# A change to a kernel

A Trainium2 kernel in Tile. Each change is traced through the code before it is run; then its result is given, and at the end why.

## The inputs

From the reference program:

~~~python
D_MODEL = 1024
BATCH = 1
SEQ = 256
DEPTH = 2
GRID_W = 64
CTX_LEN = 256
HEAD_DIM = 64
A_HEADS = 6
A_KV_HEADS = 2
WINDOW = 128
B_HEADS = 4
NA_ROWS = 8
NA_COLS = 16
C_HEADS = 6
C_KV_HEADS = 2
MIX_WIDTH = (A_HEADS + B_HEADS + C_HEADS) * HEAD_DIM
Q_BLOCK = 128
ROPE_BASE = 10000.0
N_EXPERTS = 16
N_EXPERT_GROUPS = 4
TOP_K = 2
D_EXPERT = 512
EXPERT_BLOCK = 512
N_MOD = 6
LN_EPS = 1e-6
QK_EPS = 1e-6
NEG_INF = -1e30
DEEPNORM_ALPHA = (2 * DEPTH) ** 0.25
DEEPNORM_BETA = (8 * DEPTH) ** -0.25
PROJ_SIZES = (A_HEADS * HEAD_DIM, A_KV_HEADS * HEAD_DIM, A_KV_HEADS * HEAD_DIM,
              B_HEADS * HEAD_DIM, B_HEADS * HEAD_DIM, B_HEADS * HEAD_DIM,
              C_HEADS * HEAD_DIM, C_KV_HEADS * HEAD_DIM, C_KV_HEADS * HEAD_DIM)
PROJ_WIDTH = sum(PROJ_SIZES)
VALUE_SLOTS = (2, 5, 8)
kernel_name = 'hybrid_dit_parallel_heads_grouped_moe'
_drawn_inputs = setup_inputs
def setup_inputs(seed: int = 0) -> dict:
    key = jax.random.key(seed)
    ks = jax.random.split(key, 21)
    nrm = jax.random.normal
    f32 = jnp.float32
    col_scale = np.concatenate([np.full((s,), DEEPNORM_BETA if i in VALUE_SLOTS else 1.0, np.float32)
                                for i, s in enumerate(PROJ_SIZES)])
    return {
        'x': nrm(ks[0], (BATCH, SEQ, D_MODEL), f32),
        'c': nrm(ks[1], (BATCH, D_MODEL), f32),
        'ctx': nrm(ks[2], (BATCH, CTX_LEN, D_MODEL), f32),
        'c_ctx': nrm(ks[3], (D_MODEL,), f32),
        'w_in': nrm(ks[4], (DEPTH, D_MODEL, PROJ_WIDTH), f32) * (D_MODEL ** -0.5) * jnp.asarray(col_scale),
        'w_out': nrm(ks[5], (DEPTH, MIX_WIDTH, D_MODEL), f32) * (MIX_WIDTH ** -0.5 * DEEPNORM_BETA),
        'sink': 0.5 * nrm(ks[6], (DEPTH, A_HEADS), f32),
        'rpb': 0.1 * nrm(ks[7], (DEPTH, B_HEADS, 2 * NA_ROWS - 1, 2 * NA_COLS - 1), f32),
        'q_gain': 1.0 + 0.05 * nrm(ks[8], (DEPTH, HEAD_DIM), f32),
        'k_gain': 1.0 + 0.05 * nrm(ks[9], (DEPTH, HEAD_DIM), f32),
        'w_ada': nrm(ks[10], (DEPTH, D_MODEL, N_MOD * D_MODEL), f32) * (0.1 * D_MODEL ** -0.5),
        'b_ada': 0.01 * nrm(ks[11], (DEPTH, N_MOD * D_MODEL), f32),
        'ln1_g': 1.0 + 0.05 * nrm(ks[12], (DEPTH, D_MODEL), f32),
        'ln1_b': 0.01 * nrm(ks[13], (DEPTH, D_MODEL), f32),
        'ln2_g': 1.0 + 0.05 * nrm(ks[14], (DEPTH, D_MODEL), f32),
        'ln2_b': 0.01 * nrm(ks[15], (DEPTH, D_MODEL), f32),
        'w_router': nrm(ks[16], (D_MODEL, N_EXPERTS), f32) * (D_MODEL ** -0.5),
        'router_bias': 0.01 * nrm(ks[17], (N_EXPERTS,), f32),
        'w1': nrm(ks[18], (DEPTH, N_EXPERTS, D_MODEL, D_EXPERT), f32) * (D_MODEL ** -0.5),
        'w3': nrm(ks[19], (DEPTH, N_EXPERTS, D_MODEL, D_EXPERT), f32) * (D_MODEL ** -0.5),
        'w2': nrm(ks[20], (DEPTH, N_EXPERTS, D_EXPERT, D_MODEL), f32) * (D_EXPERT ** -0.5 * DEEPNORM_BETA),
    }
def setup_inputs(seed=0):
    import zlib
    import numpy as np
    out = dict(_drawn_inputs(seed))
    spreads = {}
    factors = {'sink': 38.277, 'rpb': 22.873, 'q_gain': 8.0, 'k_gain': 5.395}
    for name, (base, spread) in spreads.items():
        noise = np.random.default_rng([zlib.crc32(name.encode()), seed]).standard_normal(out[name].shape)
        drawn = base * np.exp(spread * noise) if base else spread * noise
        out[name] = jnp.asarray(drawn.astype(out[name].dtype))
    for name, factor in factors.items():
        out[name] = (out[name] * factor).astype(out[name].dtype)
    return out
~~~

## The kernel

This version passes the check below. Parts that the changes do not touch are left out, as marked.

~~~python
from contextlib import ExitStack
import numpy as np
import concourse.bass as bass
import concourse.tile as tile
from concourse import mybir
from concourse._compat import with_exitstack
F32 = mybir.dt.float32
F32R = mybir.dt.float32r
BF16 = mybir.dt.bfloat16
I32 = mybir.dt.int32
U32 = mybir.dt.uint32
AF = mybir.ActivationFunctionType
ALU = mybir.AluOpType
AX = mybir.AxisListType
PSUM = bass.MemoryType.PSUM
DRAM = bass.MemoryType.DRAM
P = 128
D = 1024
KT = 8
L = 2
NT_LAT = 2
GRID_W = 64
N_TOK = 512
HD = 64
NE = 16
DE = 512
CAP = (112, 64)
ALPHA = float((2 * L) ** 0.25)
EPS = 1e-6
NEG = -1e30
RPB_W = 127
BIG_TOK = 16384.0
RING_A = 3
ADA_EARLY = 2
RING_U = 4
RING_B = 3
DEPTH = 4
PACE = 8
A_ORDER = (0, 3, 1, 4, 2, 5)
CONSTS = {}
_off = 0
for _n, _w in (("ident", 128), ("bmask", 64), ("sel", 2), ("cosx", 128), ("sinx", 128), ("iota", 128),               ("ig", 4), ("ie", 16), ("aux", 4), ("tri", 128), ("maskA", 256), ("ones", 128)):
    if _n == "tri":
        N_KEEP = _off
    CONSTS[_n] = (_off, _w)
    _off += _w
N_CONST = _off
def const_blob():
    c = np.zeros((P, N_CONST), np.float32)
    def put(name, a):
        o, w = CONSTS[name]
        c[:, o:o + w] = a
# ... lines 53 to 56 left out
    m1 = np.where(i[None, :] >= i[:, None], 0.0, NEG)
# ... lines 58 to 68 left out
    put("ones", 1.0)
    put("aux", i[:, None] + P * np.arange(4)[None, :] - BIG_TOK)
    put("sel", (i[:, None] % 32 == np.arange(2)[None, :]).astype(np.float32))
    put("ig", np.arange(4))
# ... lines 73 to 75 left out
def layers(ctx: ExitStack, tc: tile.TileContext, x_in, x_ctx, c_in, w_in, w_out, w_ada, rows_in, lnv, sink, gains, rpbp,
           w_router, rbias, w1, w3, w2, consts, ln2c, bcol_in, out, dbg=None):
    nc = tc.nc
    V, S, G, T = nc.vector, nc.scalar, nc.gpsimd, nc.tensor
    def dump(name, ap):
        if dbg is not None and name in dbg:
            nc.sync.dma_start(dbg[name], ap)
    cpool = ctx.enter_context(tc.tile_pool(name="const", bufs=1))
    xpool = ctx.enter_context(tc.tile_pool(name="xs", bufs=1))
    ring = ctx.enter_context(tc.tile_pool(name="ring", bufs=RING_A))
    ringu = ctx.enter_context(tc.tile_pool(name="ringu", bufs=RING_U))
    wsp = ctx.enter_context(tc.tile_pool(name="wsp", bufs=3))
    sm = ctx.enter_context(tc.tile_pool(name="sm", bufs=6))
    dpool = ctx.enter_context(tc.tile_pool(name="dram", bufs=1, space=DRAM))
    cst = cpool.tile([P, N_KEEP], F32, name="cst")
    cT = cpool.tile([P, KT, 2], F32, name="cT")
    S.dma_start(cT, c_in)
    xs = xpool.tile([P, 4, D], F32, name="xs")
    nc.sync.dma_start(cst, consts[:, :N_KEEP])
    def cc(name):
        o, w = CONSTS[name]
        return cst[:, o:o + w]
# ... lines 98 to 100 left out
    cbf = cpool.tile([P, P + N_CONST - N_KEEP], BF16, name="cbf")
    G.tensor_copy(cbf[:, :P], ident)
    c2 = ringu.tile([P, 2048], F32, tag="wu", name="c2")[:, :N_CONST - N_KEEP]
    S.dma_start(c2, consts[:, N_KEEP:])
    G.tensor_copy(cbf[:, P:], c2)
    def cb(name):
        o, w = CONSTS[name]
        return cbf[:, P + o - N_KEEP:P + o - N_KEEP + w]
    identb = cbf[:, :P]
    identr = cpool.tile([P, P], F32R, name="identr")
# ... lines 111 to 113 left out
    sinkb = cpool.tile([P, L * 6], F32, name="sinkb")
    G.dma_start(sinkb, sink.partition_broadcast(P))
    nsink = cpool.tile([P, L * 6], F32, name="nsink")
    G.tensor_scalar(out=nsink, in0=sinkb, scalar1=-1.0, scalar2=None, op0=ALU.mult)
    gainb = cpool.tile([P, L, 4, HD], F32, name="gainb")
    G.dma_start(gainb.rearrange("p l f d -> p (l f d)"), gains.partition_broadcast(P))
    rbb = cpool.tile([P, NE], F32, name="rbb")
    G.dma_start(rbb, rbias.partition_broadcast(P))
    wr = cpool.tile([P, KT, NE], F32, name="wr")
    G.dma_start(wr, w_router)
    epsc = cpool.tile([P, 1], F32, name="epsc")
    V.memset(epsc, EPS)
    csil = cpool.tile([P, KT, 32], F32, name="csil")
    V.memset(csil, 0.0)
    S.activation(out=csil[:, :, 0:2], in_=cT, func=AF.Silu)
    lncol = cpool.tile([P, 2, KT], F32, name="lncol")
    G.dma_start(lncol, ln2c)
    zeros = cpool.tile([P, 128], F32, name="zeros")
    V.memset(zeros, 0.0)
    def zero_rows(a):
        n = a.shape[0] * a.shape[1] // (P * 128)
        return S.dma_start(a.rearrange("(p a) (b c) -> p (a b) c", p=P, c=128),
                           zeros[:, None, :].to_broadcast([P, n, 128]))
    def unit(src, pool=ring, tag="w"):
        t = pool.tile([P, 2048], F32, tag=tag, name="w")
        keep["unit"] = nc.sync.dma_start(t, src)
        return t
    def split_w(w, n=1024):
        h = wsp.tile([P, n], F32R, tag="wh", name="wh")
        lo = wsp.tile([P, n], F32R, tag="wl", name="wl")
        S.copy(h, w)
        V.tensor_tensor(out=lo, in0=w, in1=h.bitcast(F32), op=ALU.subtract)
        return h, lo
    def mm3(out_, ah, al, bh, bl, start, stop):
        T.matmul(out_, ah, bh, start=start, stop=False)
        T.matmul(out_, ah, bl, start=False, stop=False)
        T.matmul(out_, al, bh, start=False, stop=stop)
    def rsqrt(v, n):
        yi = sm.tile([P, n], I32, tag="rs_i", bufs=2, name="yi")
        V.tensor_scalar(out=yi, in0=v.bitcast(I32), scalar1=1, scalar2=None, op0=ALU.logical_shift_right)
        y = sm.tile([P, n], F32, tag="rs_y", bufs=2, name="y")
        V.tensor_scalar(out=y.bitcast(I32), in0=yi, scalar1=-1.0, scalar2=float(0x5F3759DF), op0=ALU.mult,
                        op1=ALU.add)
        for _ in range(3):
            a = sm.tile([P, n], F32, tag="rs_a", bufs=2, name="a")
            V.tensor_tensor(out=a, in0=y, in1=y, op=ALU.mult)
            b = sm.tile([P, n], F32, tag="rs_b", bufs=2, name="b")
            V.scalar_tensor_tensor(out=b, in0=a, scalar=-0.5, in1=v, op0=ALU.mult, op1=ALU.mult)
            y2 = sm.tile([P, n], F32, tag="rs_y", bufs=2, name="y2")
# ... lines 163 to 165 left out
    def stats(r):
        st = sm.tile([P, 2, 6], F32, tag="bnst", name="st")
        for j in range(2):
            V.bn_stats(out=st[:, j], in_=r[j])
        mv = sm.tile([P, 2], F32, tag="bnmv", name="mv")
        V.bn_aggr(out=mv, in_=st)
        sd = sm.tile([P, 1], F32, tag="sd", name="sd")
        S.activation(out=sd, in_=mv[:, 1:2], func=AF.Sqrt, bias=epsc)
        ve = sm.tile([P, 1], F32, tag="ve", name="ve")
        V.tensor_scalar(out=ve, in0=mv[:, 1:2], scalar1=EPS, scalar2=None, op0=ALU.add)
        def rstd():
            y = sm.tile([P, 1], F32, tag="ny", name="y")
            V.reciprocal(y, sd)
            a = sm.tile([P, 1], F32, tag="na", name="a")
            V.scalar_tensor_tensor(out=a, in0=y, scalar=y, in1=ve, op0=ALU.mult, op1=ALU.mult)
            V.tensor_scalar(out=a, in0=a, scalar1=-0.5, scalar2=1.5, op0=ALU.mult, op1=ALU.add)
            V.tensor_tensor(out=y, in0=y, in1=a, op=ALU.mult)
            nmr = sm.tile([P, 1], F32, tag="nmr", name="nmr")
            V.scalar_tensor_tensor(out=nmr, in0=mv[:, 0:1], scalar=-1.0, in1=y, op0=ALU.mult, op1=ALU.mult)
            return y, nmr
        return mv[:, 0:1], rstd
    def bcast(pool, src_row, name):
        t = pool.tile([P, D], F32, tag=name, name=name)
        G.dma_start(t.rearrange("p (g c) -> p g c", g=4), src_row)
        return t
    half = [slice(0, 512), slice(512, 1024)]
    toep = dpool.tile([L * 4, GRID_W, 7, GRID_W], F32, name="toep")
    def spread_bias(lh):
        tc.keep_in_program_order(S.dma_start(toep[lh].rearrange("q r k -> r q k"),
                    bass.AP(rpbp.tensor, (lh * 15 + 4) * RPB_W + 63, [[RPB_W, 7], [-1, GRID_W], [1, GRID_W]])))
    modd = [dpool.tile([4, P, 256], F32, name=f"modd{l}") for l in range(L)]
    def mod_row(l, v, r):
        return modd[l][v].rearrange("(g r) c -> r g c", r=32)[r].partition_broadcast(P)
    def ln_row(l, i):
        return lnv[l, i].rearrange("(g c) -> g c", g=4).partition_broadcast(P)
    ucol = [[cpool.tile([P, 2, KT], F32, name=f"ucol{l}{v}") for v in range(2)] for l in range(L)]
    def row_vec(l, v):
        t = adar.tile([P, 256], F32, tag="vec", name="vec")
        tc.keep_in_program_order(
            G.dma_start(t, rows_in[l, v].rearrange("(g c) -> g c", g=4).unsqueeze(1).broadcast_to([4, 32, 256])))
        return t
    def ada(l, v, ps, tag):
        base = row_vec(l, v)
        row = adar.tile([P, 256], F32, tag="row", name="row")
        for u in range(4):
            w = unit(w_ada[l, v, u])
            acc = ps().tile([P, 512], F32, tag=tag, name="ada")
# ... lines 213 to 216 left out
            if u == 0 and v in (1, 2, 4, 5):
                V.scalar_tensor_tensor(out=row, in0=acc[:, 0:256], scalar=1.0, in1=base, op0=ALU.add,
                                       op1=ALU.add)
            else:
                V.tensor_tensor(out=row, in0=acc[:, 0:256], in1=base if u == 0 else row, op=ALU.add)
            if u < 3:
                yield
        if v < 2:
            acc = ps().tile([P, 512], F32, tag=tag, name="adat")
# ... lines 226 to 231 left out
        elif v == 3:
            keep["sh2"] = row
        elif v == 4:
            g2 = adar.tile([P, 256], F32, tag="row2", name="g2", bufs=1)
            V.tensor_tensor(out=g2, in0=row, in1=row_vec(l, 6), op=ALU.mult)
            G.dma_start(modd[l][1], g2)
            b2 = adar.tile([P, 256], F32, tag="row2", name="b2", bufs=1)
            V.tensor_tensor(out=b2, in0=row, in1=row_vec(l, 7), op=ALU.mult)
            V.tensor_tensor(out=b2, in0=b2, in1=keep["sh2"], op=ALU.add)
            G.dma_start(modd[l][2], b2)
        else:
            G.dma_start(modd[l][3], row)
    ysum = [dpool.tile([n * P, D], F32, name=f"ysum{l}") for l, n in enumerate((4, 2))]
    first_units = []
    keep = {}
    adar = ctx.enter_context(tc.tile_pool(name="adar", bufs=2))
    bcol = adar.tile([P, 256], F32, tag="row2", name="bcol", bufs=1)[:, :2 * KT].rearrange("p (v k) -> p v k", v=2)
    S.dma_start(bcol, bcol_in)
    def ada_first(b, ps, tag, place):
        for v in (1, 0):
            w = place(w_ada[0, v, b])
            acc = ps.tile([P, 512], F32, tag=tag, name="ada")
# ... lines 254 to 258 left out
            row = adar.tile([P, 256], F32, tag="row", name="row")
            V.tensor_copy(row, acc[:, 0:256])
            acc = ps.tile([P, 512], F32, tag=tag, name="adat")
# ... lines 262 to 267 left out
    def ada_steps(ps, tag, todo):
        for a, v in todo:
            yield from ada(a, v, ps, tag)
            if (a, v) == (1, 1):
                fold_norm()
            yield
    def all_of(steps):
        for _ in steps:
            pass
    def fold_norm():
        sc, sh = ucol[1]
        t = sm.tile([P, 2, KT], F32, tag="fold", name="fold")
        V.tensor_tensor(out=t, in0=sc, in1=lncol[:, 1][:, None, :].to_broadcast([P, 2, KT]), op=ALU.mult)
        V.tensor_tensor(out=sh, in0=sh, in1=t, op=ALU.add)
        V.tensor_tensor(out=sc, in0=sc, in1=lncol[:, 0][:, None, :].to_broadcast([P, 2, KT]), op=ALU.mult)
    def pre_moe(l, sb, sr):
        last = l == L - 1
        n_out = 2 if last else 4
        n_q = n_out * P
        with ExitStack() as st, ExitStack() as su:
            with ExitStack() as sa:
                now = {}
                more_ada = ada_steps(lambda: now["ps"], "s", [(a, v) for a in range(l, L) for v in (range(2, 6) if a == l else range(ADA_EARLY))])
                ap_ = sa.enter_context(tc.tile_pool(name="attn", bufs=1, side="right"))
                qkt = {}
                vt = ap_.tile([P, 4, 512], F32, name="vt")
                wk = sa.enter_context(tc.tile_pool(name="wk", bufs=2, side="right"))
                att = xs if not last else xs[:, 2:4]
                heads = {"A": 6, "B": 4, "C": 6}
                col0 = {"A": 0, "B": 384, "C": 640}
# ... lines 298 to 305 left out
                def evac(out_, in_):
                    nev[0] += 1
                    if nev[0] % 2:
                        S.copy(out_, in_)
                    else:
                        V.tensor_copy(out_, in_)
                class Bank:
                    def __init__(self, key):
                        self.grp, self.b, self.h0, self.h1 = banks[key]
                        self.nb = 1 if self.b < 2 else 2
                        self.nh = self.h1 - self.h0
                        self.o = None
                        self.nm = sm.tile([P, self.nb, self.nh], F32, tag="nm", name="nm", bufs=3)
                        self.z = sm.tile([P, self.nb, self.nh], F32, tag="z", name="z", bufs=3)
                def scores(ps, bk, h):
                    grp, b, nb = bk.grp, bk.b, bk.nb
                    qk, nq = qkt[grp], heads[grp]
                    kv = h if grp == "B" else h % 2
                    kh, kl = nq + kv, nq + (8 - nq) + kv // 2
                    r = slice(64 * (kv % 2), 64 * (kv % 2) + 64)
                    s = ps.tile([P, 512], F32, tag="s", name="s")
# ... lines 327 to 338 left out
                    mx = sm.tile([P, 2], F32, tag="mx", name="mx")
# ... lines 340 to 347 left out
                    p_ = wk.tile([P, 512], F32, tag="p", name="p", bufs=3)
# ... lines 349 to 353 left out
                def values(ps, po, bk, h, p_):
# ... lines 355 to 357 left out
                    if bk.o is None:
                        bk.o = po.tile([P, 512], F32, tag="o", name="o")
                    tp = ps.tile([P, 512], F32, tag="s", name="ptp")
                    for k in range(4):
                        T.transpose(tp[:, k * P:(k + 1) * P], p_[:, k * P:(k + 1) * P], ident)
                    pt = wk.tile([P, 512], F32, tag="pt", name="pt", bufs=3)
# ... lines 364 to 372 left out
                    if bk.grp == "A":
                        es = sm.tile([P, nb, nh], F32, tag="es", name="es", bufs=2)
# ... lines 375 to 378 left out
                    rz = sm.tile([P, nb, nh], F32, tag="rz", name="rz", bufs=2)
# ... lines 380 to 385 left out
                def drain(ps, po, keep_n):
                    while len(pend) > keep_n:
                        values(ps, po, *pend.pop(0))
                def blocks(keys, depth):
                    for key in keys:
                        if key in banks:
                            bk = Bank(key)
                            for h in range(bk.h0, bk.h1):
                                pend.append((bk, h, scores(now["ps"], bk, h)))
                                drain(now["ps"], now["po"], depth)
                                yield
                wq = sa.enter_context(tc.tile_pool(name="wq", bufs=2, side="right"))
                u_hl = [[ringu.tile([P, 2048], F32, tag="wu", name="u").bitcast(F32R).rearrange("p (k c) -> p k c", k=KT)
                         for _ in range(2)] for r in range(2)]
                with ExitStack() as sp:
                    ctab = sp.enter_context(tc.tile_pool(name="ctab", bufs=1, side="right")).tile(
                        [P, 2, 4, HD], F32, name="ctab")
                    wp = sp.enter_context(tc.tile_pool(name="wp", bufs=2, side="right"))
                    pp = sp.enter_context(tc.tile_pool(name="pp", bufs=4, space=PSUM))
                    ps = sp.enter_context(tc.tile_pool(name="ps", bufs=3, space=PSUM))
                    po = sp.enter_context(tc.tile_pool(name="po", bufs=1, space=PSUM))
                    if l == 0:
                        early = [ap_.tile([P, 5120], F32, tag=tag, name="early") for tag in ("qkAB", "qkC")]
                        early = [t[:, u * 2048:u * 2048 + 2048] for t in early for u in range(2)]
                        def place(src):
                            if not early:
                                return unit(src)
                            t = early.pop(0)
                            nc.sync.dma_start(t, src)
                            return t
# ... lines 416 to 420 left out
                    def modulate(k2):
                        for r in range(2):
# ... lines 423 to 425 left out
                            tp = ps.tile([P, 512], F32, tag="s", name="xtp")
# ... lines 427 to 431 left out
                            uf = wp.tile([P, 512], F32, tag="wa", name="uf")
# ... lines 433 to 446 left out
                    def rope(src, t, h0, h1, ca, sn):
                        n = h1 - h0
                        sh = src[:, h0 * HD:h1 * HD]
                        t1 = wp.tile([P, 512], F32, tag="wa", name="t1")
                        t2 = wp.tile([P, 512], F32, tag="wb", name="t2")
# ... lines 452 to 460 left out
                    def finish(grp, t, src, lo, rs=None):
# ... lines 462 to 464 left out
                        if grp not in qkt:
                            qkt[grp] = ap_.tile([P, 10, N_TOK], F32R, tag="qkC" if grp == "C" else "qkAB",
# ... lines 467 to 485 left out
                        hl = wq.tile([P, 1280], F32R, tag="hl", name="hl")
# ... lines 487 to 500 left out
                        while a < n:
                            m = min(4, n - a)
                            tp = now["ps"].tile([P, 512], F32R, tag="s", name="qtp")
# ... lines 504 to 509 left out
                    def project(grp):
                        lo = lows[grp]
                        acc = [pp.tile([P, 512], F32, tag="pp", name=f"pj{t}") for t in range(4)]
# ... lines 513 to 531 left out
                        for t in range(4):
                            c = wq.tile([P, 512], F32, tag="wc", name="pc", bufs=4)
# ... lines 534 to 536 left out
                        if grp == "C":
                            ss = sm.tile([P, 4, 8], F32, tag="ss", name="ss", bufs=1)
                            if last:
                                V.memset(ss, 1.0)
                            for t in range(4):
                                sq = wp.tile([P, 512], F32, tag="wb", name="sq")
# ... lines 543 to 552 left out
                    def tidy():
                        if todo:
                            finish(*todo.pop(0))
# ... lines 556 to 583 left out
                with ExitStack() as sp:
                    wk2 = sp.enter_context(tc.tile_pool(name="wk2", bufs=1, side="right"))
                    ps = sp.enter_context(tc.tile_pool(name="ps_b", bufs=6, space=PSUM))
                    po = sp.enter_context(tc.tile_pool(name="po_b", bufs=2, space=PSUM))
                    o_hl = [ringu.tile([P, 2048], F32, tag="wu", name="o").bitcast(F32R).rearrange(
                        "p (x k c) -> p x k c", x=2, k=KT) for _ in range(n_out)]
                    bt = wk2.tile([P, 2, 4, 256], F32, name="bias")
# ... lines 591 to 612 left out
                    for t in range(n_out):
                        for a in range(0, KT, 4):
                            tp = ps.tile([P, 512], F32, tag="s", name="otp")
# ... lines 616 to 624 left out
                    if l > 0:
                        lg, lb = [wk2.tile([P, D], F32, name=f"lnb{i}") for i in range(2)]
# ... lines 627 to 631 left out
            rt = sr.enter_context(tc.tile_pool(name="rt", bufs=1, side="right"))
            bcp = st.enter_context(tc.tile_pool(name="bc", bufs=1, side="right"))
            tmp = st.enter_context(tc.tile_pool(name="tmp", bufs=2, side="right"))
            wos = su.enter_context(tc.tile_pool(name="wos", bufs=1))
            u2d = dpool.tile([n_out * P, D], F32, name=f"u2d{l}")
            aff = sm.tile([P, n_out, NE], F32, tag="aff", bufs=1, name="aff")
            mods = {}
            def load_mods(r):
                mods[r] = [bcast(bcp, mod_row(l, v, r), f"mod{v}") for v in range(3)]
# ... lines 641 to 644 left out
            pp = st.enter_context(tc.tile_pool(name="po", bufs=4, space=PSUM))
            pt2 = st.enter_context(tc.tile_pool(name="po2", bufs=2, space=PSUM))
            lgt = st.enter_context(tc.tile_pool(name="po3", bufs=1, space=PSUM)).tile([P, 512], F32, name="lgt")
            whl = []
            def w_half(kt):
                if kt % 2 == 0:
                    whl.append(unit(w_out[l, kt // 2]))
                w = whl[kt // 2][:, kt % 2 * 1024:kt % 2 * 1024 + 1024]
                if kt < 3:
                    return split_w(w)
                h = wos.tile([P, 1024], F32R, name=f"h{kt}")
                lo = wos.tile([P, 1024], F32R, name=f"l{kt}")
                S.copy(h, w)
                V.tensor_tensor(out=lo, in0=w, in1=h.bitcast(F32), op=ALU.subtract)
                return h, lo
            def product(t, n, kt, acc):
                wh, wl = ws[kt]
                mm3(acc, o_hl[t][:, 0, kt], o_hl[t][:, 1, kt], wh[:, half[n]], wl[:, half[n]],
                    start=(kt == 0), stop=(kt == 7))
            def residual(t, n, z, acc):
                V.tensor_tensor(out=z[:, half[n]], in0=acc, in1=mods[t // 2][0][:, half[n]], op=ALU.mult)
                V.scalar_tensor_tensor(out=z[:, half[n]], in0=xs[:, t, half[n]], scalar=ALPHA, in1=z[:, half[n]],
                                       op0=ALU.mult, op1=ALU.add)
            def post_norm(t, z):
                _, gg, bb = mods[t // 2]
                mean, rstd = stats([z[:, h] for h in half])
                u2 = tmp.tile([P, D], F32, tag="u2", name="u2")
# ... lines 672 to 685 left out
            def router(t, u2):
                for hf in range(2):
                    tp = pt2.tile([P, 512], F32, tag="tp", name="u2p")
# ... lines 689 to 691 left out
                    ut = tmp.tile([P, 512], F32, tag="u2t", name="ut")
# ... lines 693 to 699 left out
            for t in range(n_out):
                acc = [pp.tile([P, 512], F32, tag="acc", name="oacc") for n in range(2)]
                z = tmp.tile([P, D], F32, tag="z", name="z")
# ... lines 703 to 716 left out
                if t == n_out - 1:
                    su.close()
                    ringb = sb.enter_context(tc.tile_pool(name="ringb", bufs=RING_B))
# ... lines 720 to 724 left out
    def route(l, aff, nt, mp, ps):
        cap = CAP[l]
        sh = [P, nt, NE]
        tt = lambda nm, shape=sh, dt=F32: mp.tile(shape, dt, name=nm)
        sel = tt("sel")
        gs, g2 = tt("gs", [P, nt, 8]), tt("g2", [P, nt, 4])
        G.memset(gs, 4 * NEG)
        V.tensor_tensor(out=sel, in0=aff, in1=rbb[:, None, :].to_broadcast(sh), op=ALU.add)
        s4 = sel.rearrange("p t (g e) -> p (t g) e", e=4)
        hi, lo = tt("hi", [P, nt * 4, 2]), tt("lo", [P, nt * 4, 2])
        V.tensor_tensor(out=hi, in0=s4[:, :, 0::2], in1=s4[:, :, 1::2], op=ALU.max)
        V.tensor_tensor(out=lo, in0=s4[:, :, 0::2], in1=s4[:, :, 1::2], op=ALU.min)
        g2f = g2.rearrange("p t g -> p (t g)")
        h1 = tt("h1", [P, nt * 4])
        V.tensor_tensor(out=h1, in0=hi[:, :, 0], in1=hi[:, :, 1], op=ALU.min)
        V.tensor_tensor(out=g2f, in0=lo[:, :, 0], in1=lo[:, :, 1], op=ALU.max)
        V.tensor_tensor(out=hi[:, :, 0], in0=hi[:, :, 0], in1=hi[:, :, 1], op=ALU.max)
        V.tensor_tensor(out=g2f, in0=g2f, in1=h1, op=ALU.max)
        V.tensor_tensor(out=gs[:, :, 0:4], in0=hi[:, :, 0].rearrange("p (t g) -> p t g", g=4), in1=g2, op=ALU.add)
        def top(src, key):
            m8, i8 = tt(f"m8{key}", [P, nt, 8]), tt(f"i8{key}", [P, nt, 8], U32)
            for t in range(nt):
                V.max(out=m8[:, t], in_=src[:, t])
            for t in range(nt):
                V.max_index(out=i8[:, t], in_max=m8[:, t], in_values=src[:, t])
            f8 = tt(f"f8{key}", [P, nt, 2])
            V.tensor_copy(f8, i8[:, :, 0:2])
            return f8
        gi = top(gs, "g")
        off = tt("off", [P, nt, 4])
        V.tensor_tensor(out=off, in0=cc("ig")[:, None, :].to_broadcast([P, nt, 4]),
                        in1=gi[:, :, 0:1].to_broadcast([P, nt, 4]), op=ALU.not_equal)
        V.scalar_tensor_tensor(out=s4, in0=off.rearrange("p t g -> p (t g)").unsqueeze(2).to_broadcast([P, nt * 4, 4]),
                               scalar=NEG, in1=s4, op0=ALU.mult, op1=ALU.add)
        ei = top(sel, "e")
        ohs = []
        for k in range(2):
            oh = tt(f"oh{k}")
            V.tensor_tensor(out=oh, in0=cc("ie")[:, None, :].to_broadcast(sh), in1=ei[:, :, k:k + 1].to_broadcast(sh),
                            op=ALU.is_equal)
            ohs.append(oh)
        aux = tt("auxg", [P, nt, NE, 2])
        G.tensor_copy(aux[:, :, :, 0], cc("aux")[:, :nt].unsqueeze(2).to_broadcast(sh))
        ohb = tt("ohb", sh, BF16)
        V.tensor_tensor(out=ohb, in0=ohs[0], in1=ohs[1], op=ALU.add)
        pp = ps.tile([P, 512], F32, tag="ix", name="posp")
        for t in range(nt):
            for t0 in range(t + 1):
                T.matmul(pp[:, t * NE:(t + 1) * NE], trib if t0 == t else onesb, ohb[:, t0], start=(t0 == 0),
                         stop=(t0 == t))
        for t in range(nt):
            T.matmul(pp[:, 128:128 + NE], onesb, ohb[:, t], start=(t == 0), stop=(t == nt - 1))
        chosen, gsum = tt("chosen"), tt("gsum", [P, nt])
        V.tensor_tensor(out=chosen, in0=aff, in1=ohb, op=ALU.mult)
        V.reduce_sum(out=gsum, in_=chosen, axis=AX.X)
        V.reciprocal(gsum, gsum)
        V.tensor_tensor(out=aux[:, :, :, 1], in0=chosen, in1=gsum.unsqueeze(2).to_broadcast(sh), op=ALU.mult)
        posm = tt("posm")
        V.tensor_scalar(out=posm, in0=ohb, scalar1=-1.0, scalar2=4096.0, op0=ALU.add, op1=ALU.mult)
        V.tensor_tensor(out=posm, in0=posm, in1=pp[:, 0:nt * NE].rearrange("p (t e) -> p t e", e=NE), op=ALU.add)
# ... lines 785 to 788 left out
        V.reduce_max(out=most, in_=counts, axis=AX.X)
        V.tensor_copy(most_i, most)
        return posm, aux, counts, most_i
    class Experts:
        def __init__(self, l, nt, u2d, m1, m2, ps1, ps2):
            self.m1 = m1
            self.l, self.nt, self.cap, self.u2d = l, nt, CAP[l], u2d
            self.m2, self.ps1, self.ps2 = m2, ps1, ps2
        def tokens(self, pm, ax):
            nt, cap, m1 = self.nt, self.cap, self.m1
            oh = m1.tile([P, nt, cap], F32, tag="oh", name="oh")
            V.tensor_tensor(out=oh, in0=cc("iota")[:, None, :cap].to_broadcast([P, nt, cap]),
                              in1=pm.unsqueeze(2).to_broadcast([P, nt, cap]), op=ALU.is_equal)
            ix = self.ps1.tile([P, 512], F32, tag="ix", name="ix")
            for t in range(nt):
                T.matmul(ix[:cap, 0:2], oh[:, t], ax[:, t], start=(t == 0), stop=(t == nt - 1))
            ii = sm.tile([P, 1], I32, tag="ixi", name="ii")
            V.tensor_scalar(out=ii[:cap], in0=ix[:cap, 0:1], scalar1=BIG_TOK, scalar2=None, op0=ALU.add)
            gs = sm.tile([P, 1], F32, tag="gs", name="gs")
            V.tensor_copy(gs[:cap], ix[:cap, 1:2])
            xg = m1.tile([P, D], F32, tag="xg", name="xg")
            G.memset(xg[:cap], 0.0)
            keep["gather"] = G.indirect_dma_start(xg[:cap], None, self.u2d, bass.IndirectOffsetOnAxis(ap=ii[:cap], axis=0),
                                 bounds_check=nt * P - 1, oob_is_err=False)
            return xg, gs, ii, oh
        def transposed(self, src, n, tag):
            kk, cap, pool = n // P, self.cap, self.m1 if tag == "x" else self.m2
            h = pool.tile([P, kk, P], F32R, tag=tag + "h", name="h")
            lo = pool.tile([P, kk, P], F32R, tag=tag + "l", name="lo")
            for a in range(0, kk, 4):
                tp = self.ps2.tile([P, 512], F32, tag="tp", name="tp")
                for k in range(4):
                    T.transpose(tp[:, k * P:k * P + cap], src[:cap, (a + k) * P:(a + k + 1) * P], ident[:cap, :cap])
                tv = tp.rearrange("p (k c) -> p k c", k=4)[:, :, :cap]
                S.copy(h[:, a:a + 4, :cap], tv)
                V.tensor_tensor(out=lo[:, a:a + 4, :cap], in0=tv, in1=h[:, a:a + 4, :cap].bitcast(F32),
                                op=ALU.subtract)
            return h, lo
        def up(self, m, x, piece):
            cap = self.cap
            xh, xl = x
            a = self.ps1.tile([P, 512], F32, tag=f"h{m}", name="hacc")
            for u in range(2):
                for q in range(2):
                    wh, wl = split_w(piece(2 * u + q))
                    for k in range(2):
                        kt = u * 4 + q * 2 + k
                        mm3(a[:cap], xh[:, kt, :cap], xl[:, kt, :cap], wh[:, k * 512:(k + 1) * 512],
                            wl[:, k * 512:(k + 1) * 512], start=(kt == 0), stop=(kt == 7))
            if m == 1:
                return a
            hs = self.m2.tile([P, DE], F32, tag="hs", name="hs")
            S.activation(out=hs[:cap], in_=a[:cap], func=AF.Silu)
            return hs
        def gated(self, hs, a):
            V.tensor_tensor(out=hs[:self.cap], in0=hs[:self.cap], in1=a[:self.cap], op=ALU.mult)
            return hs
        def result(self, hs, piece):
            cap = self.cap
            hh, hlo = self.transposed(hs, DE, "g")
            acc = [self.ps1.tile([P, 512], F32, tag=f"y{n}", name="yacc") for n in range(2)]
            for k in range(4):
                wh, wl = split_w(piece(k))
                for n in range(2):
                    mm3(acc[n][:cap], hh[:, k, :cap], hlo[:, k, :cap], wh[:, half[n]], wl[:, half[n]],
                        start=(k == 0), stop=(k == 3))
            return acc
        def add(self, acc, gs, ii, dst):
            cap = self.cap
            y = self.m2.tile([P, D], F32, tag="y", name="y")
            for n in range(2):
                S.mul(y[:cap, half[n]], acc[n][:cap], gs[:cap])
            G.indirect_dma_start(dst, bass.IndirectOffsetOnAxis(ap=ii[:cap], axis=0), y[:cap], None,
                                 bounds_check=self.nt * P - 1, oob_is_err=False, compute_op=ALU.add)
    def moe(l, ringb, rt, u2d, aff, nt, sb, ahead):
        cap = CAP[l]
        with ExitStack() as st:
            mp = st.enter_context(tc.tile_pool(name="moe", bufs=1, side="right"))
            m1 = st.enter_context(tc.tile_pool(name="moe1", bufs=2))
            m2 = st.enter_context(tc.tile_pool(name="moe2", bufs=2))
            ps1 = st.enter_context(tc.tile_pool(name="ps1", bufs=1, space=PSUM))
            ps2 = st.enter_context(tc.tile_pool(name="ps2", bufs=2, space=PSUM))
            posm, aux, counts, most = route(l, aff, nt, rt, ps1)
            ex = Experts(l, nt, u2d, m1, m2, ps1, ps2)
            nun, recent = [0], []
            def eunit(src):
                i = nun[0]
                nun[0] += 1
                j = i % (RING_A + RING_U + RING_B)
                pool = (ring, "w") if j < RING_A else (ringu, "wu") if j < RING_A + RING_U else (ringb, "wb")
                t = pool[0].tile([P, 2048], F32, tag=pool[1], name="w")
                d = nc.sync.dma_start(t, src)
                recent.append(d)
                if i == 10:
                    order(d, first_gather, mybir.DependencyClass.Sync)
                if i >= 10:
                    order(d, recent[i - DEPTH], mybir.DependencyClass.Sync)
                if PACE <= i < 10:
                    order(d, keep["u2 written"], mybir.DependencyClass.NoSync)
                return t
            def order(a, b, kind):
                tc.add_manual_dep(a.ins, b.ins.name, mybir.DependencyInfo(kind, mybir.DependencyReason.DATA),
                                  reason="order")
            def load(w, e):
                us = early.pop(0) if early else [eunit(w[l, e, u]) for u in range(2)]
                return lambda i: us[i // 2][:, i % 2 * 1024:i % 2 * 1024 + 1024]
            early = [[eunit(w[l, e, u]) for u in range(2)] for w, e in ((w1, 0), (w3, 0), (w1, 1), (w2, 0), (w3, 1))]
            with tc.If(nc.values_load(most[0:1, 0:1], min_val=0, max_val=nt * P) > cap):
                rnd = m2.tile([P, NE], F32, name="rnd", bufs=1)
                rounds = m2.tile([P, NE], I32, name="rounds", bufs=1)
# ... lines 899 to 902 left out
                                           op1=ALU.add)
                V.tensor_copy(rounds, rnd)
                with tc.For_i(0, NE, 1) as e:
                    def load_e(w):
                        def piece(i):
                            t = m2.tile([P, 1024], F32, tag="wo", name="wo", bufs=1)
                            src = w[l, bass.ds(e, 1), i // 2].rearrange("o p c -> (o p) c")
                            nc.sync.dma_start(t, src[:, i % 2 * 1024:i % 2 * 1024 + 1024])
                            return t
                        return piece
                    pc = m2.tile([P, nt], F32, tag="pc", name="pc", bufs=1)
                    V.tensor_copy(pc, posm[:, :, bass.ds(e, 1)].rearrange("p t o -> p (t o)"))
                    axe = m2.tile([P, nt, 2], F32, tag="axe", name="axe", bufs=1)
                    V.tensor_copy(axe, aux[:, :, bass.ds(e, 1)].rearrange("p t o c -> p t (o c)"))
                    n = nc.values_load(rounds[0:1, bass.ds(e, 1)], min_val=0, max_val=n_max)
                    with tc.For_i(0, n, 1):
                        V.tensor_scalar(out=pc, in0=pc, scalar1=-float(cap), scalar2=None, op0=ALU.add)
                        xg, gs, ii, _ = ex.tokens(pc, axe)
                        x = ex.transposed(xg, D, "x")
                        hs = ex.gated(ex.up(0, x, load_e(w1)), ex.up(1, x, load_e(w3)))
                        ex.add(ex.result(hs, load_e(w2)), gs, ii, ysum[l])
            with tc.high_priority():
                toks = [ex.tokens(posm[:, :, e], aux[:, :, e]) for e in range(2)]
            first_gather = keep["gather"]
            x = ex.transposed(toks[0][0], D, "x")
            hs = ex.up(0, x, load(w1, 0))
            for e in range(NE):
                xn = ex.transposed(toks[e + 1][0], D, "x") if e + 1 < NE else None
                hs = ex.gated(hs, ex.up(1, x, load(w3, e)))
                if e + 2 < NE:
                    toks.append(ex.tokens(posm[:, :, e + 2], aux[:, :, e + 2]))
                if e == 2:
                    rows_ = [mod_row(l, 3, r) for r in range(nt // 2)]
                    if l == L - 1:
                        rows_ += [ln_row(l, 2), ln_row(l, 3)]
                    bcs = [mp.tile([P, D], F32, name=f"bcm{i}") for i in range(len(rows_))]
                    for tl, r in zip(bcs, rows_):
                        order(G.dma_start(tl.rearrange("p (g c) -> p g c", g=4), r), keep["gather"],
                              mybir.DependencyClass.NoSync)
                if e == NE - 1:
                    break
                hn = ex.up(0, xn, load(w1, e + 1))
                ex.add(ex.result(hs, load(w2, e)), *toks[e][1:3], ysum[l])
                x, hs = xn, hn
            oht = m2.tile([P, nt, P], F32R, tag="oht", name="oht", bufs=1)
            tp = ps2.tile([P, 512], F32, tag="tp", name="tp")
            for t in range(nt):
                T.transpose(tp[:cap, t * P:(t + 1) * P], toks[-1][3][:, t], ident)
            V.tensor_copy(oht[:cap].rearrange("p t c -> p (t c)"), tp[:cap, :nt * P])
            yu = [ringb.tile([P, 2048], F32, tag="wb", name="yu") for _ in range(nt // 2)]
            ys = [yu[t // 2][:, t % 2 * D:t % 2 * D + D] for t in range(nt)]
            piece = load(w2, NE - 1)
            for u in range(nt // 2):
                keep["sums"] = nc.sync.dma_start(yu[u].rearrange("p (t c) -> p t c", t=2), ysum[l].rearrange("(u t p) c -> u p t c", t=2, p=P)[u])
            acc = ex.result(hs, piece)
            ahead(order)
            with tc.high_priority():
                for t in range(nt):
                    eng = V if t < nt // 2 else G
                    eng.tensor_tensor(out=ys[t], in0=ys[t], in1=bcs[t // 2], op=ALU.mult)
                    eng.tensor_tensor(out=xs[:, t], in0=xs[:, t], in1=ys[t], op=ALU.add)
            yl, yl2 = [], [ringb.tile([P, 2048], F32, tag="wb", name="yl") for _ in range(2)]
            yt = m2.tile([P, D], F32, tag="y", name="yt")
            for r in range(nt // 2):
                yl.append([y2[:, r * D:r * D + D].bitcast(F32R) for y2 in yl2])
                for n in range(2):
                    hh, lo = [y[:cap, half[n]] for y in yl[r]]
                    V.scalar_tensor_tensor(out=yt[:cap, half[n]], in0=acc[n][:cap], scalar=toks[-1][1][:cap],
                                           in1=bcs[r][:cap, half[n]], op0=ALU.mult, op1=ALU.mult)
                    S.copy(hh, yt[:cap, half[n]])
                    V.tensor_tensor(out=lo, in0=yt[:cap, half[n]], in1=hh.bitcast(F32), op=ALU.subtract)
            for t in range(nt):
                pool, tags = ((ps1, ("h0", "h1")), (ps2, ("tp", "tp")), (ps1, ("y0", "y1")))[t % 3]
                acc = [pool.tile([P, 512], F32, tag=tag, name="racc") for tag in tags]
# ... lines 977 to 981 left out
                if l < L - 1:
                    y, nmr = rstd()
                    for n in range(2):
                        S.activation(out=xs[:, t, half[n]], in_=acc[n], func=AF.Identity, scale=y, bias=nmr)
                else:
                    z = ys[t]
                    for n in range(2):
                        V.scalar_tensor_tensor(out=z[:, half[n]], in0=acc[n], scalar=mean, in1=bcs[-2][:, half[n]],
                                               op0=ALU.subtract, op1=ALU.mult)
                    y, _ = rstd()
                    for n in range(2):
                        V.scalar_tensor_tensor(out=z[:, half[n]], in0=z[:, half[n]], scalar=y, in1=bcs[-1][:, half[n]],
                                               op0=ALU.mult, op1=ALU.add)
                        (nc.sync if n else nc.scalar).dma_start(out[t * P:(t + 1) * P, half[n]], z[:, half[n]])
            dump(f"x2_{l}", xs)
    for l in range(L):
        with ExitStack() as sb, ExitStack() as sr:
            ringb, rt, u2d, aff = pre_moe(l, sb, sr)
            def ahead(order):
                if l == 0:
                    for u in range(RING_A):
                        first_units.append(unit(w_in[1, u]))
                        order(keep["unit"], keep["sums"], mybir.DependencyClass.NoSync)
            moe(l, ringb, rt, u2d, aff, 2 if l == L - 1 else 4, sb, ahead)
def arrange(inp):
    f = lambda n: np.asarray(inp[n])
    deint = np.concatenate([np.arange(0, HD, 2), np.arange(1, HD, 2)])
    swap = np.concatenate([np.arange(1, HD, 2), np.arange(0, HD, 2)])
# ... lines 1010 to 1048 left out
    up = lambda a: cont(a.reshape(L, NE, 2, 4, P, DE).swapaxes(3, 4)).reshape(L, NE, 2, P, 2048)
# ... lines 1050 to 1054 left out
ORDER = ["x", "ctx", "c", "w_in", "w_out", "w_ada", "rows", "lnv", "sink", "gains", "rpb", "w_router", "router_bias",
         "w1", "w3", "w2", "consts", "ln2c", "bcol"]
def kernel(**inputs):
# ... lines 1058 to 1062 left out
    for name in ORDER:
        a = np.ascontiguousarray(arr[name])
        feeds[f"in_{name}_dram"] = a
        args.append(nc.dram_tensor(f"in_{name}_dram", a.shape, mybir.dt.from_np(a.dtype), kind="ExternalInput").ap())
    args.append(nc.dram_tensor("out_0_dram", (256, D), F32, kind="ExternalOutput").ap())
# ... lines 1068 to 1072 left out
~~~

## The check

Each version is built for the chip and then run in the instruction-level simulator with its race detector on. The run must end, and the outputs must be finite and agree with the reference within bounds. A version can fail by a data race, a semaphore race, a deadlock, NaN or inf, wrong values, a read of memory that it has not written, or a refusal by the build. The simulator fills memory that was never written with NaN and refuses most reads of bytes that still belong to an earlier tile. Tile gives a tile its slot at its first write; tiles of one tag take their slots in the order in which the code first writes them, while other ready work may be reordered; a deadlock over slots is found when the kernel is built. The race detector takes semaphore waits and drains, with what follows from them, as order. Queue order serves between TensorE's matmuls and transposes, except in the row-tile case below; on another engine it does not order a compute instruction's write after an earlier compute instruction's read, whatever the distance. It also counts as data races, when nothing orders them, two engines on one PSUM bank and 32-partition quadrant, reads included; two matmuls from different row tiles of one tiling mode into one bank and quadrant; and two Pool instructions in which different Q7 cores both read or both write the same 16 partitions, the cores being counted from each operand's start partition. A wait on an engine's compute instruction covers its earlier compute instructions. Most reads of SBUF or PSUM bytes last written under another tensor's name are refused, padding included.

## Change 1, to the kernel above

~~~diff
--- before.py
+++ after.py
@@ -134,15 +134,22 @@
         n = a.shape[0] * a.shape[1] // (P * 128)
         return S.dma_start(a.rearrange("(p a) (b c) -> p (a b) c", p=P, c=128),
                            zeros[:, None, :].to_broadcast([P, n, 128]))
+    keep = {}
     def unit(src, pool=ring, tag="w"):
         t = pool.tile([P, 2048], F32, tag=tag, name="w")
         keep["unit"] = nc.sync.dma_start(t, src)
         return t
-    def split_w(w, n=1024):
+    def order(a, b, kind):
+        tc.add_manual_dep(a.ins, b.ins.name, mybir.DependencyInfo(kind, mybir.DependencyReason.DATA), reason="order")
+    def split_w(w, n=1024, eng=V):
+        if isinstance(w, tuple):
+            return w
         h = wsp.tile([P, n], F32R, tag="wh", name="wh")
         lo = wsp.tile([P, n], F32R, tag="wl", name="wl")
         S.copy(h, w)
-        V.tensor_tensor(out=lo, in0=w, in1=h.bitcast(F32), op=ALU.subtract)
+        d = eng.tensor_tensor(out=lo, in0=w, in1=h.bitcast(F32), op=ALU.subtract)
+        if "index" in keep:
+            order(d, keep["index"], mybir.DependencyClass.NoSync)
         return h, lo
     def mm3(out_, ah, al, bh, bl, start, stop):
         T.matmul(out_, ah, bh, start=start, stop=False)
@@ -243,7 +250,6 @@
             G.dma_start(modd[l][3], row)
     ysum = [dpool.tile([n * P, D], F32, name=f"ysum{l}") for l, n in enumerate((4, 2))]
     first_units = []
-    keep = {}
     adar = ctx.enter_context(tc.tile_pool(name="adar", bufs=2))
     bcol = adar.tile([P, 256], F32, tag="row2", name="bcol", bufs=1)[:, :2 * KT].rearrange("p (v k) -> p v k", v=2)
     S.dma_start(bcol, bcol_in)
@@ -803,14 +809,14 @@
             for t in range(nt):
                 T.matmul(ix[:cap, 0:2], oh[:, t], ax[:, t], start=(t == 0), stop=(t == nt - 1))
             ii = sm.tile([P, 1], I32, tag="ixi", name="ii")
-            V.tensor_scalar(out=ii[:cap], in0=ix[:cap, 0:1], scalar1=BIG_TOK, scalar2=None, op0=ALU.add)
+            found = V.tensor_scalar(out=ii[:cap], in0=ix[:cap, 0:1], scalar1=BIG_TOK, scalar2=None, op0=ALU.add)
             gs = sm.tile([P, 1], F32, tag="gs", name="gs")
             V.tensor_copy(gs[:cap], ix[:cap, 1:2])
             xg = m1.tile([P, D], F32, tag="xg", name="xg")
             G.memset(xg[:cap], 0.0)
             keep["gather"] = G.indirect_dma_start(xg[:cap], None, self.u2d, bass.IndirectOffsetOnAxis(ap=ii[:cap], axis=0),
                                  bounds_check=nt * P - 1, oob_is_err=False)
-            return xg, gs, ii, oh
+            return xg, gs, ii, oh, found
         def transposed(self, src, n, tag):
             kk, cap, pool = n // P, self.cap, self.m1 if tag == "x" else self.m2
             h = pool.tile([P, kk, P], F32R, tag=tag + "h", name="h")
@@ -824,13 +830,13 @@
                 V.tensor_tensor(out=lo[:, a:a + 4, :cap], in0=tv, in1=h[:, a:a + 4, :cap].bitcast(F32),
                                 op=ALU.subtract)
             return h, lo
-        def up(self, m, x, piece):
+        def up(self, m, x, pieces):
             cap = self.cap
             xh, xl = x
             a = self.ps1.tile([P, 512], F32, tag=f"h{m}", name="hacc")
             for u in range(2):
                 for q in range(2):
-                    wh, wl = split_w(piece(2 * u + q))
+                    wh, wl = split_w(pieces[2 * u + q])
                     for k in range(2):
                         kt = u * 4 + q * 2 + k
                         mm3(a[:cap], xh[:, kt, :cap], xl[:, kt, :cap], wh[:, k * 512:(k + 1) * 512],
@@ -843,12 +849,12 @@
         def gated(self, hs, a):
             V.tensor_tensor(out=hs[:self.cap], in0=hs[:self.cap], in1=a[:self.cap], op=ALU.mult)
             return hs
-        def result(self, hs, piece):
+        def result(self, hs, pieces):
             cap = self.cap
             hh, hlo = self.transposed(hs, DE, "g")
             acc = [self.ps1.tile([P, 512], F32, tag=f"y{n}", name="yacc") for n in range(2)]
             for k in range(4):
-                wh, wl = split_w(piece(k))
+                wh, wl = split_w(pieces[k])
                 for n in range(2):
                     mm3(acc[n][:cap], hh[:, k, :cap], hlo[:, k, :cap], wh[:, half[n]], wl[:, half[n]],
                         start=(k == 0), stop=(k == 3))
@@ -886,13 +892,15 @@
                 if PACE <= i < 10:
                     order(d, keep["u2 written"], mybir.DependencyClass.NoSync)
                 return t
-            def order(a, b, kind):
-                tc.add_manual_dep(a.ins, b.ins.name, mybir.DependencyInfo(kind, mybir.DependencyReason.DATA),
-                                  reason="order")
             def load(w, e):
-                us = early.pop(0) if early else [eunit(w[l, e, u]) for u in range(2)]
-                return lambda i: us[i // 2][:, i % 2 * 1024:i % 2 * 1024 + 1024]
-            early = [[eunit(w[l, e, u]) for u in range(2)] for w, e in ((w1, 0), (w3, 0), (w1, 1), (w2, 0), (w3, 1))]
+                if early:
+                    return early.pop(0)
+                us = [eunit(w[l, e, u]) for u in range(2)]
+                return [us[i // 2][:, i % 2 * 1024:i % 2 * 1024 + 1024] for i in range(4)]
+            early = []
+            early = [load(w, e) for w, e in ((w1, 0), (w3, 0), (w1, 1), (w2, 0), (w3, 1))]
+            for i in range(2):
+                early[0][i] = split_w(early[0][i], eng=G)
             with tc.If(nc.values_load(most[0:1, 0:1], min_val=0, max_val=nt * P) > cap):
                 rnd = m2.tile([P, NE], F32, name="rnd", bufs=1)
                 rounds = m2.tile([P, NE], I32, name="rounds", bufs=1)
@@ -903,13 +911,14 @@
                                            op1=ALU.add)
                 V.tensor_copy(rounds, rnd)
                 with tc.For_i(0, NE, 1) as e:
-                    def load_e(w):
-                        def piece(i):
+                    class Quarters:
+                        def __init__(self, w):
+                            self.w = w
+                        def __getitem__(self, i):
                             t = m2.tile([P, 1024], F32, tag="wo", name="wo", bufs=1)
-                            src = w[l, bass.ds(e, 1), i // 2].rearrange("o p c -> (o p) c")
+                            src = self.w[l, bass.ds(e, 1), i // 2].rearrange("o p c -> (o p) c")
                             nc.sync.dma_start(t, src[:, i % 2 * 1024:i % 2 * 1024 + 1024])
                             return t
-                        return piece
                     pc = m2.tile([P, nt], F32, tag="pc", name="pc", bufs=1)
                     V.tensor_copy(pc, posm[:, :, bass.ds(e, 1)].rearrange("p t o -> p (t o)"))
                     axe = m2.tile([P, nt, 2], F32, tag="axe", name="axe", bufs=1)
@@ -917,15 +926,17 @@
                     n = nc.values_load(rounds[0:1, bass.ds(e, 1)], min_val=0, max_val=n_max)
                     with tc.For_i(0, n, 1):
                         V.tensor_scalar(out=pc, in0=pc, scalar1=-float(cap), scalar2=None, op0=ALU.add)
-                        xg, gs, ii, _ = ex.tokens(pc, axe)
+                        xg, gs, ii = ex.tokens(pc, axe)[:3]
                         x = ex.transposed(xg, D, "x")
-                        hs = ex.gated(ex.up(0, x, load_e(w1)), ex.up(1, x, load_e(w3)))
-                        ex.add(ex.result(hs, load_e(w2)), gs, ii, ysum[l])
+                        hs = ex.gated(ex.up(0, x, Quarters(w1)), ex.up(1, x, Quarters(w3)))
+                        ex.add(ex.result(hs, Quarters(w2)), gs, ii, ysum[l])
             with tc.high_priority():
                 toks = [ex.tokens(posm[:, :, e], aux[:, :, e]) for e in range(2)]
             first_gather = keep["gather"]
+            keep["index"] = toks[-1][4]
             x = ex.transposed(toks[0][0], D, "x")
             hs = ex.up(0, x, load(w1, 0))
+            del keep["index"]
             for e in range(NE):
                 xn = ex.transposed(toks[e + 1][0], D, "x") if e + 1 < NE else None
                 hs = ex.gated(hs, ex.up(1, x, load(w3, e)))
~~~

### Trace

1. Hunks, in order.
- `keep = {}` moves above `unit`, and `order` moves from `moe` to `layers`.
- `split_w` passes tuples through, takes `eng`, and adds a NoSync edge to `keep["index"]` when that key exists. It touches tags "wh"/"wl" of `wsp` (3 slots each, 4 KiB per partition).
- The later `keep = {}` is removed.
- `tokens` also returns `found`, the write of `ii`.
- `up` and `result` index `pieces[...]` instead of calling.
- `load` returns a list of four [128, 1024] views. `early` is built through `load`, and `early[0][0:2]` is replaced by split pairs whose subtraction runs on Pool, before the `tc.If`.
- In the `If`, `Quarters` replaces `load_e`, and `tokens(...)[:3]` is unpacked.
- After it, `keep["index"]` is set around `ex.up(0, x, load(w1, 0))`, then deleted.

2. Names. Does anything use `keep` or `order` before it exists? `keep` now precedes `unit`, its first printed user, and removing the second assignment means nothing is wiped. `eunit` calls `order`, found in the enclosing `layers`, and `ahead(order)` passes the same function. `first_gather` is read only at i = 10. The five early loads use i = 0..9, so i = 10 comes from `load(w2, 1)`, long after `first_gather = keep["gather"]`. Closed.

3. `load` and `early`. `early = []` precedes the comprehension, so each call falls through to `eunit`; the name is rebound only at the end. Contents: w1/0 units 0,1; w3/0 units 2,3; w1/1 units 4,5; w2/0 units 6,7; w3/1 units 8,9. Consumption is `load(w1,0)`, `load(w3,0)`, `load(w1,1)`, `load(w2,0)`, `load(w3,1)`, the same sequence. The last trip takes `load(w3, 15)`, and `piece = load(w2, 15)` is a four-entry list handed to `result`. Index 2u+q runs 0..3, and view i is `us[i // 2]` columns i%2*1024, the bytes the old lambda gave. `early[0][0]` and `[1]` are both halves of unit 0. Values unchanged.

4. `Quarters`. `__getitem__` allocates tag "wo" (one slot), loads and returns a tile, one per call. `up` calls it once per piece, with the split reading it before the next load writes. `self.w` is set per instance. `e` is the loop variable while the body is traced, since the later Python `for e` rebinds it only afterwards. `isinstance(w, tuple)` is not expected of a tile or view. Closed.

5. Can the early splits get slots? In `pre_moe`, `w_half` for kt 0,1,2 fills all three "wh"/"wl" slots, held as `ws[kt]` until the last t's `product`. The early pairs take their slots after those TensorE readers. Those products need w_out units and `o_hl`, nothing from the new instructions. The Pool subtraction may wait for them, but no product waits for an instruction that must follow it on Pool. No cycle.

6. Slots across the `If`. The pairs occupy two of three slots, and their readers are `mm3` in `up(0, ...)` after the `If`. Inside the body each round makes 4 + 4 + 4 = 12 splits in the same tags. Does split 2 of a round need a slot held by a pair? Slots come from a free pool, so split 1 takes the third slot and is read by its two `mm3` (six matmuls). It is then released, and split 2 takes the same one; split 12 does likewise. Neither `up` nor `result` holds an earlier piece while asking for the next. One slot therefore suffices, at lower overlap. A strictly cyclic slot choice would ask for the first pair's slot on the body's second split and would block; the free pool answers that. At the next round the third slot is free again, so the back edge starts from the same state.

7. After the `If`. `up(0)` consumes pairs 0 and 1 without a new tile. `split_w(pieces[2])` needs a third slot, free after the block; `pieces[3]` can take one released by pair 0's matmuls, traced before it. Later trips rotate over all three. No hold remains.

8. Does the `index` edge close a cycle? It ties two Vector subtractions (pieces 2 and 3) to `found` of `toks[1]`, also on Vector and traced earlier. `found` needs `ix` (one "ix" slot, released by the Vector reads of token set 0), `oh` (two slots for two sets), and the position data from `route`. None depends on pieces 2 or 3. The argument order matches `order(d, first_gather, ...)`: later instruction first. `del` runs before any other split, so layer 1's splits in `pre_moe` never see a layer 0 entry. On one engine a NoSync edge demands only issue order, and no data passes along it. Closed.

9. Is the Pool subtraction legal? Its operands are `w` (ring, SBUF fp32), `h.bitcast(F32)` (SBUF) and `lo` (SBUF float32r). No PSUM operand, so the Trainium skill's GPSIMD page bar on PSUM is not met. The passing code already runs `G.tensor_tensor` on fp32 tiles. The Trainium skill does not say how Pool rounds a float32r output. The residual is a small term either way, and the same dtype is declared as from Vector. Small risk at the build.

10. Races. All operands start at partition 0 with 128 rows, so each Q7 core touches its own 16 partitions, as in neighbouring full-height memsets and copies. `h` is written by `S.copy` and read by Pool, while `lo` goes from Pool to TensorE; both are cross-engine tile accesses for which Tile emits waits. Shared-port contention with Vector delays without reordering data. The unit 0 ring slot is next loaded after its Scalar and Pool readers, which are tracked accessors. Closed.

11. Tuple indices. `toks[e][1:3]` is still (gs, ii), `toks[-1][3]` is `oh`, and `toks[-1][4]` is `found`. No tile is added to any pool, so space is unchanged.

12. Parts of `moe` (899 to 902, 977 to 981), `project` and `route` are left out; the verdict does not rest on them.

13. Weighing. No certain fault appears. The riskiest access is a pair of "wh"/"wl" tiles living across a dynamic block that reuses their tags. It is closed by the third slot, and by each body split being fully read by its `mm3` before the next. The residual risks are a slot deadlock there and the float32r output on Pool. The forecast is a pass.

Verdict before the run: it passes the check (chance of passing: 79 in 100).

### Result

The version deadlocked.

~~~text
DeadlockException: Deadlock detected!
Tile w_3980 (needed by I-3981, InstDMACopy from kernel.py::886) is waiting for a slot of tag 'wu' of pool 'ringu' (bufs=4); all of that tag's slots are held by w_3314, w_3316, w_3318, w_3320.
Tile wh_3437 (needed by I-3350, BassTileConditionalBlock from kernel.py::904) is waiting for a slot of tag 'wh' (without tag= or offset=, a tile's tag is its name) of pool 'wsp' (bufs=3); only 2 of that tag's slots are held (by wh_3328, wh_3332), but this control-flow block can't start until as many are free as its body uses.
If the tiles on a line above must be live at the same time, raise bufs= for their tag or give some of them another tag.
  line 1079, in kernel: with tile.TileContext(nc, schedule_with_timeline_sim=True) as tc:
~~~

## Trying a fix

The second line of the message names the fault. The block at line 904, the `tc.If`, uses tag 'wh' of `wsp` (bufs=3), and wh_3328 and wh_3332 hold two slots. They are the pairs from `split_w(early[0][i], eng=G)`, read only by `up(0, ...)` after the block. One slot is free, but the block reserves beforehand all that its body uses. Step 6 assumed that one slot recycled inside the body would suffice. Tag 'wl' has the same count. The 'wu' line follows: w_3980 waits for w_3314 to w_3320, four early units whose readers come after the block. The body needs slots apart from the pairs. More `wsp` slots cost 8 KiB each; `bcm0` and `bcm1` are 4 KiB tiles in `mp`, unused until `e == 2`, so the body can split there.

~~~diff
--- before.py
+++ after.py
@@ -142,9 +142,9 @@
     def order(a, b, kind):
         tc.add_manual_dep(a.ins, b.ins.name, mybir.DependencyInfo(kind, mybir.DependencyReason.DATA), reason="order")
-    def split_w(w, n=1024, eng=V):
+    def split_w(w, n=1024, eng=V, pool=wsp, tags=("wh", "wl")):
         if isinstance(w, tuple):
             return w
-        h = wsp.tile([P, n], F32R, tag="wh", name="wh")
-        lo = wsp.tile([P, n], F32R, tag="wl", name="wl")
+        h = pool.tile([P, n], F32R, tag=tags[0], name="wh")
+        lo = pool.tile([P, n], F32R, tag=tags[1], name="wl")
         S.copy(h, w)
         d = eng.tensor_tensor(out=lo, in0=w, in1=h.bitcast(F32), op=ALU.subtract)
@@ -919,5 +919,5 @@
                             src = self.w[l, bass.ds(e, 1), i // 2].rearrange("o p c -> (o p) c")
                             nc.sync.dma_start(t, src[:, i % 2 * 1024:i % 2 * 1024 + 1024])
-                            return t
+                            return split_w(t, pool=mp, tags=("bcm0", "bcm1"))
                     pc = m2.tile([P, nt], F32, tag="pc", name="pc", bufs=1)
                     V.tensor_copy(pc, posm[:, :, bass.ds(e, 1)].rearrange("p t o -> p (t o)"))
~~~

The body no longer touches `wsp`, so two held pairs cannot stop the block. It needs one slot each of `bcm0` and `bcm1`, empty then in both layers; every split is read by its `mm3` before the next, and `up` and `result` pass the tuple through. Both shapes are 4 KiB per partition, so space should not grow. What remains is a fault hidden behind the deadlock, chiefly the Pool subtraction with a float32r output. A pass is likely. Chance of passing: 82 in 100.

The patched version passed the check.

The pass confirms that the pairs held over the block were the obstacle, and that the build and the simulator take the Pool subtraction; the patched version was not run on a chip. The patch cures the fault: the early splits stay, and the body stops drawing on `wsp`. It gives up overlap between splits inside the body, now one pair at a time. A larger `bufs` on `wsp`, which the message also offers, might serve if space allows; it was not tried, and the message does not print how many slots the body uses.

## Why change 1 failed

The deciding rule comes from the message: a control-flow block starts only when as many slots of a tag are free as its body uses. The pairs' last readers, the `mm3` calls in `up(0, ...)`, come after the block and use `x` and an "h0" accumulator, whose tags the body also uses and writes first; tiles of one tag are first written in the order of the code, so these readers cannot run ahead of the block. Before the change, no split made earlier was kept for a reader after the block.

On a chip. The build stops while the instructions are being ordered, so no program exists and nothing reaches a chip.

The trace in hindsight. Step 6 asked the right question and closed it wrongly: "One slot therefore suffices, at lower overlap." Its count of 12 splits per round is right. What went unchecked was whether a control-flow block may start with only one of the tag's three slots free and recycle it inside.

The printed code offered the warning: `bufs=3` on `wsp`, two pairs kept over `with tc.If(`, and a body that calls `split_w` through both `up` and `result`. Counting the slots held at that line against the body's use would have shown the conflict.

Step 5's "No cycle" looked only at the `pre_moe` holders. Step 7's "free after the block" and step 13's closing rest on the same assumption as step 6. Step 2 also misnames a load: after the ten early units, i = 10 comes from `load(w1, 2)` in trip e = 1, not from `load(w2, 1)`. It is still written after `first_gather` is set, so that slip hides no fault. Step 13 did list a slot deadlock at the right place as a residual risk. The float32r output on Pool, the other risk it listed, did no harm in the check once the patched version ran.

To carry over. When a change moves a tile's first write before a control-flow block, such as this `tc.If`, while its readers stay after it, add the slots held over the block to those that the body uses of the same tag; the body's demand must be free before the block starts. With three slots in the tag, possible reuse inside the body did not lower that demand to one; in the patch, whose tags have one slot each, that one slot serves all twelve splits of a round.
